# A change to a kernel

A Trainium2 kernel in raw Bass. Each change is traced through the code before it is run; then its result is given, and at the end why.

## The inputs

From the reference program:

~~~python
D_MODEL = 1024
BATCH = 1
SEQ = 256
DEPTH = 2
GDN_HEADS = 4
GDN_DK = 128
GDN_DV = 128
CONV_WIDTH = 4
GDN_CHUNK = 64
ATT_HEADS = 4
ATT_DH = 128
IDX_HEADS = 4
IDX_DH = 64
TOPK_MAX = 256
Q_BLOCK = 128
GLA_HEADS = 4
GLA_DK = D_MODEL // 2 // GLA_HEADS
GLA_DV = D_MODEL // GLA_HEADS
GLA_RANK = 16
GLA_TAU = 16.0
GLA_CHUNK = 64
N_GROUPS = 4
EXPERTS_PER_GROUP = 8
N_EXPERTS = N_GROUPS * EXPERTS_PER_GROUP
TOP_K_EXPERTS = 2
D_EXPERT = 512
MOE_BLOCK = 128
ROPE_THETA = 10000.0
EPS = 1e-6
GDN_QK = GDN_HEADS * GDN_DK
GDN_V = GDN_HEADS * GDN_DV
ATT_W = ATT_HEADS * ATT_DH
EVEN_SPLITS = [GDN_QK, GDN_QK, GDN_V, GDN_V, GDN_HEADS, GDN_HEADS,
               ATT_W, ATT_W, ATT_W, IDX_HEADS * IDX_DH, IDX_DH, IDX_HEADS]
EVEN_IN = int(sum(EVEN_SPLITS))
EVEN_MIX = GDN_V + ATT_W
ODD_SPLITS = [GLA_HEADS * GLA_DK, GLA_HEADS * GLA_DK, GLA_HEADS * GLA_DV,
              GLA_HEADS * GLA_DV, GLA_RANK]
ODD_IN = int(sum(ODD_SPLITS))
ODD_MIX = GLA_HEADS * GLA_DV
def setup_inputs(seed=0):
    out = dict(first_inputs(seed))
    for name, value in second_inputs(seed + 1).items():
        if name != "x":
            out[name + "_2"] = value
    return out
def setup_inputs(seed=0):
    import zlib
    import numpy as np
    out = dict(_drawn_inputs(seed))
    spreads = {}
    factors = {'norm_mix': 3.481,
     'norm_ffn': 2.97,
     'gdn_dt_bias': 8.0,
     'gdn_out_norm': 7.42,
     'gla_b_gate2': 4.635,
     'gla_out_norm': 8.0,
     'router_group_b': 8.0,
     'router_exp_b': 6.865,
     'hawk_norm_2': 6.181,
     'hawk_gate_a_b_2': 8.0,
     'hawk_gate_x_b_2': 8.0,
     'hawk_mem_norm_2': 8.0,
     'nsa_norm_2': 8.0,
     'nsa_pe_k_2': 8.0,
     'nsa_pe_v_2': 12.903,
     'nsa_mem_norm_2': 8.0,
     'final_norm_2': 7.961}
    for name, (base, spread) in spreads.items():
        noise = np.random.default_rng([zlib.crc32(name.encode()), seed]).standard_normal(out[name].shape)
        drawn = base * np.exp(spread * noise) if base else spread * noise
        out[name] = jnp.asarray(drawn.astype(out[name].dtype))
    for name, factor in factors.items():
        out[name] = (out[name] * factor).astype(out[name].dtype)
    return out
~~~

## The kernel

This version passes the check below. Parts that the changes do not touch are left out, as marked.

~~~python
from contextlib import ExitStack
import numpy as np
import concourse.bass as bass
from concourse import mybir
F32 = mybir.dt.float32
I32 = mybir.dt.int32
U32 = mybir.dt.uint32
ALU = mybir.AluOpType
ACT = mybir.ActivationFunctionType
AX = mybir.AxisListType
P = 128
T = 256
TT = T // P
D = 1024
KD = D // P
# ... lines 16 to 25 left out
EXPERTS = 32
GROUPS = 4
PER_GROUP = EXPERTS // GROUPS
# ... lines 29 to 35 stand in the diff
SLOPES_NSA = np.exp2(-8.0 * np.arange(1, 17) / 16).astype(np.float32)
DIL = ((128, 1), (512, 4), (2048, 16))
NSA_H = 16
HD = 64
CMP_BLOCK = 32
# ... lines 41 to 44 left out
C_IDENT = 0
# ... lines 46 to 51 left out
C_IOTA = C_CAUSAL + TT * T
C_INV = C_IOTA + EXPERTS
C_GRP = C_INV + 64 + 32
C_HEAD = C_GRP + EXPERTS
C_ANY = C_HEAD + 8
# ... lines 57 to 63 stand in the diff
def constants():
    a = np.zeros((P, C_END), np.float32)
    r, c = np.arange(P)[:, None], np.arange(P)[None, :]
# ... lines 67 to 73 left out
    d = np.zeros((P, CD_END), np.float32)
    for t in range(TT):
# ... lines 76 to 80 left out
        for n, ok in enumerate(kinds):
            d[:, (n * TT + t) * T:(n * TT + t + 1) * T] = np.where(ok, dist, FAR)
        end = np.arange(NCMP)[None, :] * CMP_STRIDE + CMP_BLOCK - 1
        cd = (i - end).astype(np.float32)
        a[:, C_ANY + t] = (cd >= 0).any(axis=1)
        far = np.where(cd >= 0, cd, FAR).astype(np.float32)
        for h in range(NSA_H):
            at = CD_CMP + ((h % 2) * TT + t) * 128 + (h // 2) * 16
            d[:, at:at + NCMP] = SLOPES_NSA[h] * far
            d[:, at + NCMP] = SLOPES_NSA[h] * np.float32(FAR)
            if t == TT - 1:
                d[:, CD_NSA + h * T:CD_NSA + (h + 1) * T] = SLOPES_NSA[h] * np.where(dist >= 0, dist, FAR).astype(np.float32)
# ... lines 93 to 101 stand in the diff
        a[:, at:at + dim // 2] = 1.0 / (np.float32(ROPE_THETA) ** (np.arange(0, dim, 2, dtype=np.float32) / np.float32(dim)))
    return a, d
class Signal:
    def __init__(self, sem):
        self.sem, self.n, self.start = sem, 0, 0
    def up(self, k=1):
        self.n += k
        return self.sem
    def at(self, k):
        return self.start + k
# ... lines 112 to 138 left out
def program(nc, A, consts, dists, out, last_stage=None):
    with ExitStack() as ctx, ExitStack() as end:
        names = {}
        def sb(stack, name, shape, dt=F32):
            names[name] = names.get(name, 0) + 1
            return stack.enter_context(nc.sbuf_tensor(name if names[name] == 1 else f"{name}_{names[name]}", shape, dt))
        def sem(name):
            return ctx.enter_context(nc.semaphore(name))
# ... lines 147 to 150 left out
        kc = sb(ctx, "kc", [P, C_END])
# ... lines 152 to 157 left out
        bank = [ctx.enter_context(nc.psum_tensor(f"bank{i}", [P, 512], F32)) for i in range(8)]
        expert_out = nc.dram_tensor("expert_out", (EXPERTS * CAP, D), F32, kind="Internal").ap()
        gate_rows = nc.dram_tensor("gate_rows", (2, EXPERTS, T), F32, kind="Internal").ap()
        ident = kc[:, C_IDENT:C_IDENT + P]
        ones = kc[:, C_ONES:C_ONES + P]
        triu = kc[:, C_TRIU:C_TRIU + P]
        def level(n):
            return kc[:, C_LEVEL + n * P:C_LEVEL + (n + 1) * P]
        far_pairs = kc[:, C_FAR:C_FAR + P]
        causal = kc[:, C_CAUSAL:C_CAUSAL + TT * T].rearrange("p (t s) -> p t s", t=TT)
        iota = kc[:, C_IOTA:C_IOTA + EXPERTS]
# ... lines 169 to 174 stand in the diff
            at, rows = where[name]
            return table[:, at + k0:at + (rows if n is None else k0 + n)]
# ... lines 177 to 248 left out
        for half in range(2):
# ... lines 250 to 263 left out
        for half in range(2):
# ... lines 265 to 309 left out
        gates = [memory_kv, sb(st_first, "gates1", [P, 2, D])]
# ... lines 311 to 335 left out
                xn = sb(st, "xn", [P, TT, D])
# ... lines 337 to 487 left out
        def norm_stage(src, gain, shift, dst, load=None, xn=None):
# ... lines 489 to 491 left out
                    xn = sb(st, "xn", [P, TT, D])
# ... lines 493 to 622 left out
        def to_tokens(dst, at=0, n=512, scale=1.0, src_at=0):
            return lambda pair: [(dst[:, t, at:at + n], pair[t][:, src_at:src_at + n], scale) for t in range(TT)]
        def to_channels(dst, m0, scale=1.0):
# ... lines 626 to 648 left out
                        xn = sb(st, "xn", [P, TT, D])
# ... lines 650 to 1126 left out
        def delta_rule(mixed, conv, za, gates, rn):
            U = TT * H
            with ExitStack() as st:
# ... lines 1130 to 1154 left out
                with ExitStack() as st_d:
# ... lines 1156 to 1161 left out
                    products, masked, turned0 = signal("products_ready"), signal("blocks_masked"), signal("tiles_turned")
# ... lines 1163 to 1165 left out
                    zeros_in, start = signal("expert_rows_cleared"), met.n
                    def halves(t):
                        return [t[:, 4 * b:4 * b + 4, :].rearrange("p u i -> p (u i)") for b in range(2)]
                    with Stage(whole, met) as block:
                        @block.gpsimd
                        def _(pool):
                            pool.wait_ge(consts_in.sem, consts_in.n)
                            pool.wait_ge(met.sem, start)
                            zeros = causal[:, 1, 0:P].unsqueeze(1).to_broadcast([P, D // P, P])
                            for n in range(EXPERTS * CAP // P):
                                pool.dma_start(expert_out[n * P:(n + 1) * P, :].rearrange("r (c n) -> r c n", n=P), zeros).then_inc(zeros_in.up(16), 16)
                        @block.scalar
                        def _(act):
                            act.wait_ge(diff.sem, diff.at(1))
                            nc.scalar.activation(decay[:, :, :], decay[:, :, :], ACT.Exp).then_inc(decayed.up(), 1)
                            nc.scalar.activation(egc, gc, ACT.Exp)
                            nc.scalar.activation(kscale, kscale, ACT.Exp)
                            nc.scalar.activation(qg[:, :, :], qg[:, :, :], ACT.Exp)
                            for b in range(2):
                                act.wait_ge(turned0.sem, turned0.at(b + 1))
                                nc.scalar.copy(halves(inv)[b], bank[1 + b][:, :]).then_inc(x_copied.up(), 1)
                            for n in range(1, LEVELS):
                                for b in range(2):
                                    act.wait_ge(x_ready.sem, x_ready.at(2 * (n - 1) + b + 1))
                                    nc.scalar.copy(halves(step)[b], bank[1 + b][:, :]).then_inc(x_copied.up(), 1)
                        @block.vector
                        def _(dve):
                            nc.vector.tensor_copy(wide[:, :, :], g.unsqueeze(2).to_broadcast([P, U, P])).then_inc(g_ready.up(), 1)
# ... lines 1194 to 1206 left out
                            dve.wait_ge(products.sem, products.at(1))
                            for b in range(2):
                                nc.vector.tensor_tensor(halves(lower)[b], bank[3 + b][:, :], halves(decay)[b], ALU.mult).then_inc(vector_steps.up(), 1)
# ... lines 1210 to 1374 left out
        def routing_stage(layer, st, gate_free, routes, parts, gate_halves, mem, plainT):
# ... lines 1376 to 1380 left out
            index = sb(st, "index", [P, TT, 2, 8], U32)
# ... lines 1382 to 1397 left out
            with Stage(whole, met) as block:
# ... lines 1399 to 1465 left out
                def _(dve):
# ... lines 1467 to 1519 left out
                    nc.vector.tensor_reduce(mostf[:, :], bank[5][:, TT * EXPERTS:(TT + 1) * EXPERTS], AX.X, ALU.max)
                    nc.vector.scalar_tensor_tensor(place[:, :, :], iota.unsqueeze(1).to_broadcast([P, TT, EXPERTS]), float(CAP), placed,
# ... lines 1522 to 1529 stand in the diff
                    dve.wait_ge(vector_steps.sem, vector_steps.n)
                    nc.vector.tensor_tensor(spot[:, :], spotf[:, :], empty[:, :], ALU.add)
# ... lines 1532 to 1540 left out
                    nc.vector.tensor_copy(rows[:, :], bank[6][0:EXPERTS, 0:T]).then_inc(rows_ready.up(), 1)
# ... lines 1542 to 1544 left out
        def experts_stage(layer, gates, xn, gain, shift, parts, gate_halves, taken, mem, final_row, final_row_in, next_gain, next_shift):
            c0 = first[f"experts{layer}"]
            PAIRS = EXPERTS // 2
            def layer_signal(name):
                return signal(f"{name}{layer}")
            with ExitStack() as st:
# ... lines 1551 to 1556 left out
                rows = sb(st, "weight_rows", [EXPERTS, T])
                hid_free = layer_signal("hidden_free")
                after_pair = memory_at[layer]
                bounds = sorted(after_pair)
                plainT, lastT = (taken[:, t, :, :].rearrange("p n d -> p (n d)").rearrange("p (k t) -> p k t", t=T) for t in range(TT))
                scaledT = {"hawk": mem[:, :, :].rearrange("p t d -> p (t d)").rearrange("p (k t) -> p k t", t=T), "nsa": lastT} if mem is not None else {}
# ... lines 1563 to 1569 stand in the diff
                gate_in = [layer_signal(f"gate{q}_in_") for q in range(2)]
                silu_done, gated_done = layer_signal("silu_done"), layer_signal("gated_done")
# ... lines 1572 to 1584 stand in the diff
                total_sums, roots, unused = sums[:, 0:2, :], sums[:, 2:4, :], sums[:, 4, 0:1]
                turned_rows = [taken[:, t, 1, :] for t in range(TT)]
                unscaled_rows = [taken[:, t, 0, :] if layer else x[:, t, :] for t in range(TT)]
                x_added, row_scaled, squared = signal("x_added"), signal("keys_scaled"), signal("heads_squared")
# ... lines 1589 to 1603 stand in the diff
                def chunk_of(e, part):
                    return c0 + 3 * e + part + sum(e >= 2 * pair for pair in bounds)
                def spans(first_pair, last_pair):
                    edges = [first_pair, *bounds, last_pair]
                    return list(zip(edges[:-1], edges[1:]))
                def weights(pair, q):
                    return [slot(chunk_of(2 * pair + q, part)) for part in range(3)]
                def weights_in(pe, pair, i, q, part):
                    c = chunk_of(2 * pair + q, part)
                    pe.wait_ge(landed[c % RING].sem, landed_at[c] - 16 * pair + 16 * i)
                for e in range(EXPERTS):
                    for part in range(3):
                        signalled, n = frees_from[part]
                        freed[chunk_of(e, part)] = (signalled.sem, n(e))
# ... lines 1618 to 1621 left out
                values_ready, memory_kept, memory_scaled = signal("memory_values_ready"), signal("memory_kept"), signal("memory_scaled")
                def memory_products(pe, pair, value_bank, key_bank):
# ... lines 1624 to 1628 left out
                    if n:
                        pe.wait_ge(memory_kept.sem, memory_kept.at(2 * n))
# ... lines 1631 to 1681 left out
                def norm_scalar(act):
# ... lines 1683 to 1690 left out
                    nc.scalar.activation(roots[:, 0:1 + layer, :], total_sums[:, 0:1 + layer, :], ACT.Sqrt, scale=1.0 / D).then_inc(root.up(), 1)
# ... lines 1692 to 1699 left out
                with Stage(whole, met) as block:
# ... lines 1701 to 1704 left out
                    def _(pool):
                        pool.wait_ge(met.sem, start)
                        fullest = pool.value_load(most[0:1, 0:1], min_val=0, max_val=T)
                        with pool.If(fullest > CAP):
                            for q in range(2):
                                pool.dma_start(gate_b[:, q, :], gate_rows[layer, q].partition_broadcast(P)).then_inc(gate_in[q].up(16), 16)
                            flat_rows = gate_rows[layer].rearrange("e t -> (e t)")
                            with pool.Fori(0, PAIRS - 1) as i:
                                for q in range(2):
                                    e = 2 * i + q
                                    pool.wait_ge(hid_free.sem, hid_free.start + 2 + FT * (e + 1))
                                    pool.dma_start(gate_b[:, q, :], flat_rows[bass.ds((e + 2) * T, T)].partition_broadcast(P))\
# ... lines 1717 to 1727 stand in the diff
                                for n in range(2):
                                    pool.indirect_dma_start(taken[:, t, n, :], None, expert_out,
                                                            bass.IndirectOffsetOnAxis(ap=row[:, t, n:n + 1], axis=0)).then_inc(taken_in[t].sem, 16)
                    @block.tensor
# ... lines 1732 to 1803 stand in the diff
                            two_experts(0, 0, True)
# ... lines 1805 to 1811 stand in the diff
                            add_late(1)
                        with pe.Else():
                            pe.wait_ge(zeroed.sem, 1)
# ... lines 1815 to 1817 left out
                            def all_tokens(pair, i):
                                for q in range(2):
                                    e = 2 * i + q
                                    w1, w3, w2 = weights(pair, q)
                                    for part in range(2):
                                        weights_in(pe, pair, i, q, part)
                                    for f in range(FT):
                                        pe.wait_ge(hid_free.sem, hid_free.start + FT * e + f + 1)
# ... lines 1826 to 1829 left out
                                        last.then_inc(hid_ready.sem, 1)
                                    weights_in(pe, pair, i, q, 2)
                                    for f in range(FT):
                                        pe.wait_ge(hid_free.sem, hid_free.start + 2 + FT * e + f + 1)
                                        for t in range(TT):
                                            for half in range(2):
                                                last = nc.tensor.matmul(y[t][half][:, :], hid[:, f, t * P:(t + 1) * P],
                                                                        w2[:, f, half * 512:(half + 1) * 512], start=False, stop=False,
                                                                        skip_group_check=True)
# ... lines 1839 to 1848 left out
                            last.then_inc(summed.sem, 1)
                            pe.wait_ge(sum_steps.sem, 2 * TT)
# ... lines 1851 to 1855 left out
                    def _(act):
# ... lines 1857 to 1859 left out
                        with act.If(fullest > CAP):
                            act.wait_ge(signals["gate_rows_stored"].sem, signals["gate_rows_stored"].n)
                            def all_tokens(i):
                                for q in range(2):
                                    for f in range(FT):
                                        u = FT * (2 * i + q) + f
                                        act.wait_ge(hid_ready.sem, hid_ready.start + u + 1)
                                        act.wait_ge(hid_free.sem, hid_free.start + u + 1)
                                        nc.scalar.activation(act_h[:, f % 2, :], bank[f % 2][:, 0:T], ACT.Silu).then_inc(silu_done.sem, 1)
# ... lines 1869 to 1874 left out
                                    all_tokens(i)
# ... lines 1876 to 1895 stand in the diff
                            for a, b in spans(1, PAIRS - 1):
                                if a in after_pair:
# ... lines 1898 to 1908 stand in the diff
                    def _(dve):
                        fullest = dve.value_load(most[0:1, 0:1], min_val=0, max_val=T)
                        with dve.If(fullest > CAP):
                            nc.vector.memset(zero[:, :], 0.0).then_inc(zeroed.sem, 1)
                            with dve.Fori(0, PAIRS) as i:
                                for q in range(2):
                                    dve.wait_ge(gate_in[q].sem, 16 * (i + 1))
                                    for f in range(FT):
                                        u = FT * (2 * i + q) + f
                                        dve.wait_ge(hid_ready.sem, hid_ready.start + u + 1)
                                        nc.vector.tensor_tensor(gated[:, f % 2, :], bank[2 + f % 2][:, 0:T], gate_b[:, q, :], ALU.mult)\
                                            .then_inc(gated_done.sem, 1)
                                        dve.wait_ge(gated_done.sem, u + 1)
                                        dve.wait_ge(silu_done.sem, u + 1)
                                        nc.vector.tensor_tensor(hid[:, f, :], gated[:, f % 2, :], act_h[:, f % 2, :], ALU.mult).then_inc(hid_free.sem, 1)
                            dve.wait_ge(summed.sem, 1)
                            for t in range(TT):
                                for half in range(2):
                                    cols = slice(half * 512, (half + 1) * 512)
                                    nc.vector.tensor_tensor(taken[:, t, 0, cols], y[t][half][:, :], gates[:, 1, cols], ALU.mult).then_inc(sum_steps.up(), 1)
                            dve.wait_ge(sum_steps.sem, sum_steps.n)
                            nc.vector.tensor_tensor(x[:, :, :], x[:, :, :], taken[:, :, 0, :], ALU.add).then_inc(x_added.sem, TT)
                        with dve.Else():
                            def find_members(e, q):
                                shape = [P, TT, CAP]
# ... lines 1934 to 1944 stand in the diff
                            def add_rows(t):
                                dve.wait_ge(taken_in[t].sem, 16 * 2)
                                for n in range(2):
                                    nc.vector.scalar_tensor_tensor(x[:, t, :], taken[:, t, n, :], gains[:, t, n:n + 1], x[:, t, :],
                                                                   ALU.mult, ALU.add).then_inc(merge_steps.up(), 1)
                                    dve.wait_ge(merge_steps.sem, merge_steps.n)
                            def two_experts(i, peeled, closing=False):
                                for q in range(2):
                                    e = 2 * i + q
                                    if closing and q == 0:
                                        dve.wait_ge(member_ready.sem, EXPERTS)
                                        for late_q in range(2):
# ... lines 1957 to 1977 stand in the diff
                            find_members(1, 1)
                            own_tokens(0, 0)
                            dve.wait_ge(gate_ready.sem, 1)
                            two_experts(0, True)
                            with dve.Fori(1, PAIRS - 1) as i:
# ... lines 1983 to 1992 stand in the diff
        def gla_mixer(mixed):
            DV = D // H
# ... lines 1995 to 1998 left out
            sums = gates[0][:, :, :].rearrange("p a (b n) -> p a b n", b=2)
            with ExitStack() as st:
# ... lines 2001 to 2020 left out
                gate_ready, row_in, squared = signal("silu_gate_ready"), signal("gain_row_in"), signal("heads_squared")
# ... lines 2022 to 2025 left out
                def live(a, n, second):
                    s = 1 << n
                    cols = slice(s, 2 * s) if second else slice(0, s)
                    return a[:, :, :].rearrange("p h (m s) -> p (h m) s", s=2 * s)[:, :, cols]
                with Stage(whole, met) as block:
# ... lines 2031 to 2034 left out
                    def _(pe):
                        def channels(j, m0, m1):
# ... lines 2037 to 2039 left out
                            for m in range(m0, m1):
                                rows = min(P, n - m * P)
# ... lines 2042 to 2053 left out
                        def scores(n):
                            pe.wait_ge(scaled.sem, scaled.at(n + 1))
                            qn, kn = qs[n % 2], ks[n % 2]
                            if n < SMALL:
# ... lines 2058 to 2060 left out
                                for u in range(2 * H):
                                    cols = slice((u // H) * P, (u // H + 1) * P)
                                    last = nc.tensor.matmul(bank[b0 + u // H][:, (u % H) * P:(u % H + 1) * P], kn[:, u % H, cols], qn[:, u % H, cols],
                                                            start=True, stop=True)
                            elif n < LEVELS:
# ... lines 2066 to 2068 left out
                                for u in range(2 * H):
                                    for j0 in range(0, P, 2 * s):
                                        rows = max(s, 32)
# ... lines 2072 to 2320 left out
                                    nc.vector.tensor_tensor(stat[:, w % 3, 0:m, 2], stat[:, w % 3, 0:m, 2], units[w]["gates"],
                                                            ALU.mult).then_inc(vector_steps.up(), 1)
# ... lines 2323 to 2479 left out
        def hawk_layer():
            G = len(DIL)
# ... lines 2482 to 2529 left out
        def nsa_layer():
            G = 2
# ... lines 2532 to 2731 left out
                                step(nc.vector.tensor_tensor(w, w, units[u]["gates"], ALU.mult))
# ... lines 2733 to 2803 left out
        def compress(rows, w2k, w2v, cmp_kT, cmp_v):
# ... lines 2805 to 2807 left out
            G, STEPS = 2, CMP_BLOCK // 2
# ... lines 2809 to 2910 left out
~~~

## The check

Each version is built for the chip and then run in the instruction-level simulator with its race detector on. The run must end, and the outputs must be finite and agree with the reference within bounds. A version can fail by a data race, a semaphore race, a deadlock, NaN or inf, wrong values, a read of memory that it has not written, or a refusal by the build. The simulator fills memory that was never written with NaN and refuses most reads of bytes that still belong to an earlier tile.

## Change 1, to the kernel above

~~~diff
--- before.py
+++ after.py
@@ -29,7 +29,8 @@
 FE = 512
 FT = FE // P
 LEVELS = 7
-CAP = 64
+CAP = 32
+NQ = P // CAP
 GLA_TAU = 16.0
 ROPE_THETA = 10000.0
 SLOPES_DIL = np.exp2(-8.0 * np.arange(1, 13) / 12).astype(np.float32)
@@ -57,7 +58,8 @@
 C_SLOT = C_ANY + TT
 C_FAR = C_SLOT + CAP
 C_SPOT = C_FAR + P
-C_END = C_SPOT + 2
+C_FOLD = C_SPOT + 2
+C_END = C_FOLD + CAP
 CD_NSA = 3 * TT * T
 CD_CMP = CD_NSA + 16 * T
 CD_END = CD_CMP + TT * 16 * 16
@@ -93,9 +95,10 @@
     a[:, C_HEAD:C_HEAD + 8] = np.arange(P)[:, None] // 16 == (np.arange(8)[None, :] % 2) * 4 + np.arange(8)[None, :] // 2
     a[:, C_FAR:C_FAR + P] = r // 16 < c // 16
     a[::32, C_PICK] = 1.0
-    a[:, C_SPOT] = 2 * (np.arange(P) % CAP) + np.arange(P) // CAP
+    a[:, C_SPOT] = NQ * (np.arange(P) % CAP) + np.arange(P) // CAP
     a[:, C_SPOT + 1] = np.arange(P) % CAP
     a[:, C_SLOT:C_SLOT + CAP] = 1 + np.arange(CAP)
+    a[:, C_FOLD:C_FOLD + CAP] = r % CAP == np.arange(CAP)[None, :]
     a[:, C_IOTA:C_IOTA + EXPERTS] = np.arange(EXPERTS)
     a[:, C_GRP:C_GRP + EXPERTS] = np.arange(EXPERTS) // PER_GROUP
     for at, dim in ((C_INV, 128), (C_INV + 64, IDX_DH)):
@@ -169,6 +172,7 @@
         group_of = kc[:, C_GRP:C_GRP + EXPERTS]
         pick = kc[:, C_PICK:C_PICK + 1]
         slot_number = kc[:, C_SLOT:C_SLOT + CAP]
+        fold = kc[:, C_FOLD:C_FOLD + CAP]
         head_of = kc[:, C_HEAD:C_HEAD + 8]
         def col(name, k0=0, n=None):
             table, where = (colA, COL_A) if name in COL_A else (colB, COL_B)
@@ -1522,8 +1526,8 @@
                                                    ALU.mult, ALU.add).then_inc(vector_steps.up(), 1)
                     dve.wait_ge(vector_steps.sem, vector_steps.n)
                     nc.vector.tensor_copy(most[:, :], mostf[:, :])
-                    nc.vector.tensor_scalar(spotf[:, :], iota, float(2 * CAP), kc[:, C_SPOT:C_SPOT + 1], ALU.mult, ALU.add)
-                    nc.vector.tensor_scalar(empty[:, :], bank[5][:, TT * EXPERTS:(TT + 1) * EXPERTS], kc[:, C_SPOT + 1:C_SPOT + 2], float(4 * EXPERTS * CAP),
+                    nc.vector.tensor_scalar(spotf[:, :], iota, float(NQ * CAP), kc[:, C_SPOT:C_SPOT + 1], ALU.mult, ALU.add)
+                    nc.vector.tensor_scalar(empty[:, :], bank[5][:, TT * EXPERTS:(TT + 1) * EXPERTS], kc[:, C_SPOT + 1:C_SPOT + 2], float(2 * NQ * EXPERTS * CAP),
                                             ALU.is_le, ALU.mult)
                     nc.vector.tensor_tensor(choice[:, :, 0:2, :], choice[:, :, 0:2, :], place[:, :, :].unsqueeze(2).to_broadcast([P, TT, 2, EXPERTS]),
                                             ALU.mult).then_inc(vector_steps.up(), 1)
@@ -1563,7 +1567,7 @@
                 with ExitStack() as st_r:
                     routing_stage(layer, st_r, hid_free, (gains, slots, row, most, spot, late_w, rows), parts, gate_halves, mem, plainT)
                 hid_ready, y_done = layer_signal("hidden_ready"), layer_signal("expert_out_ready")
-                room = sb(st, "hidden_room", [P, 3840])
+                room = sb(st, "hidden_room", [P, 3072])
                 gate_b, act_h, gated = (room[:, 512 * n:512 * (n + 1)].rearrange("p (q t) -> p q t", q=2) for n in range(3))
                 hid = room[:, 1536:2560].rearrange("p (f t) -> p f t", f=FT)
                 zero = room[:, 2560:3072]
@@ -1572,13 +1576,15 @@
                 zeroed, summed, sum_steps = layer_signal("zero_ready"), layer_signal("experts_summed"), layer_signal("sum_steps")
                 y = [[bank[4 + 2 * t + half] for half in range(2)] for t in range(TT)]
                 member = sb(st, "member", [P, 2, TT, CAP])
-                own_rows = room[:, 0:512]
-                own = room[:, 512:1536].rearrange("p (q c h s) -> p q c h s", q=2, c=KD // 2, h=2)
-                own_silu = room[:, 1536:2048].rearrange("p (q f) -> p q f", q=2)
-                own_hid = room[:, 2048:2304]
-                own_hidT = room[:, 2304:2816].rearrange("p (q f s) -> p q f s", q=2, f=FT)
-                own_y = room[:, 2816:3840].rearrange("p (q n) -> p q n", q=2)
-                gate_h = sb(st, "gate_halves", [P, 512])
+                QC = D // NQ
+                own_rows = room[:, 0:QC]
+                own = room[:, 256:768].rearrange("p (q c h s) -> p q c h s", q=2, c=KD // NQ, h=NQ)
+                own_up = room[:, 768:1280]
+                own_side = room[:, 1280:1792]
+                own_silu = room[:, 1792:1920]
+                own_hidT = room[:, 1920:2176].rearrange("p (q f s) -> p q f s", q=2, f=FT)
+                own_y = room[:, 2176:2688].rearrange("p (q n) -> p q n", q=2)
+                gate_h = sb(st, "gate_quarters", [P, QC])
                 late = sb(st, "late_member", [P, 2, TT, CAP])
                 lateT = sb(st, "late_memberT", [P, 2, T])
                 sums = sb(st, "stat", [P, 5, TT])
@@ -1589,15 +1595,16 @@
                 squares, root, inverse = signal("mean_square_ready"), signal("root_ready"), signal("norm_inverse_ready")
                 normed, tiles_turned = signal("normed"), signal("tiles_turned")
                 late_ready, late_turned, lateT_ready = layer_signal("late_member_ready"), layer_signal("late_member_turned"), layer_signal("late_memberT_ready")
-                gate_ready, late_sum = layer_signal("gate_halves_ready"), layer_signal("late_experts_summed")
-                total = [[bank[0], bank[1]], [bank[7], bank[2]]]
+                gate_ready, late_sum = zeroed, summed
+                total = bank[0:NQ]
                 member_ready, sorted_out, rows_copied = layer_signal("member_ready"), layer_signal("tokens_sorted"), layer_signal("own_rows_copied")
                 rows_turned, own_scaled, own_ready = layer_signal("own_rows_turned"), layer_signal("own_tokens_scaled"), layer_signal("own_tokens_ready")
-                own_silu_done, own_hid_done = silu_done, gated_done
-                hid_turned, hidT_ready = layer_signal("own_hidden_turned"), layer_signal("own_hiddenT_ready")
+                own_silu_done, hidT_ready = silu_done, gated_done
+                up_ready, up_copied, side_copied = layer_signal("own_up_ready"), layer_signal("own_up_copied"), layer_signal("own_side_copied")
+                up_turned, side_turned = layer_signal("own_up_turned"), layer_signal("own_side_turned")
                 y_copied, merge_steps = layer_signal("own_out_copied"), layer_signal("merge_steps")
                 taken_in = [layer_signal(f"rows{t}_taken_") for t in range(TT)]
-                y_stored = [layer_signal(f"own_out{q}_stored_") for q in range(2)]
+                y_stored = gate_in
                 start = met.n
                 frees_from = [(hid_ready, lambda e: hid_ready.start + FT * (e + 1)), (hid_ready, lambda e: hid_ready.start + FT * (e + 1)),
                               (y_done, lambda e: y_done.start + e + 1)]
@@ -1717,11 +1724,11 @@
                                         .then_inc(gate_in[q].sem, 16)
                         with pool.Else():
                             pool.wait_ge(signals["expert_rows_cleared"].sem, signals["expert_rows_cleared"].n)
-                            spots = expert_out.rearrange("r (h n) -> (r h) n", h=2)
+                            spots = expert_out.rearrange("r (h n) -> (r h) n", h=NQ)
                             for e in range(EXPERTS - 2):
                                 pool.wait_ge(y_copied.sem, e + 1)
                                 pool.indirect_dma_start(spots, bass.IndirectOffsetOnAxis(ap=spot[:, e:e + 1], axis=0), own_y[:, e % 2, :], None,
-                                                        bounds_check=2 * EXPERTS * CAP - 1, oob_is_err=False).then_inc(y_stored[e % 2].sem, 16)
+                                                        bounds_check=NQ * EXPERTS * CAP - 1, oob_is_err=False).then_inc(y_stored[e % 2].sem, 16)
                             for q in range(2):
                                 pool.wait_ge(y_stored[q].sem, 16 * (PAIRS - 1))
                             for t in range(TT):
@@ -1732,72 +1739,74 @@
                     def _(pe):
                         fullest = pe.value_load(most[0:1, 0:1], min_val=0, max_val=T)
                         with pe.If(fullest <= CAP):
-                            halves = [slice(0, CAP), slice(CAP, 2 * CAP)]
+                            quarters = [slice(h * CAP, (h + 1) * CAP) for h in range(NQ)]
                             def sort_tokens(e, q):
                                 pe.wait_ge(member_ready.sem, e + 1)
                                 for t in range(TT):
-                                    for half in range(2):
-                                        last = nc.tensor.matmul(bank[0][halves[half], :], member[:, q, t, :],
-                                                                xn[:, t, half * 512:(half + 1) * 512], start=(t == 0), stop=(t == TT - 1))
+                                    for h in range(NQ):
+                                        last = nc.tensor.matmul(bank[0][quarters[h], 0:QC], member[:, q, t, :],
+                                                                xn[:, t, h * QC:(h + 1) * QC], start=(t == 0), stop=(t == TT - 1))
                                 last.then_inc(sorted_out.sem, 1)
                             def turn_tokens(e):
                                 pe.wait_ge(rows_copied.sem, e + 1)
-                                for c in range(KD // 2):
+                                for c in range(KD // NQ):
                                     last = nc.tensor.transpose(bank[1][:, c * P:(c + 1) * P], own_rows[:, c * P:(c + 1) * P], ident)
                                 last.then_inc(rows_turned.sem, 1)
+                            def products(dst, q, w):
+                                for k in range(KD):
+                                    last = nc.tensor.matmul(dst[quarters[k % NQ], :], own[:, q, k % 2, k // 2, :], w[:, k, :], start=(k < NQ), stop=(k >= KD - NQ))
+                                return last
+                            def turn_hidden(dst, rows):
+                                for f in range(FT):
+                                    last = nc.tensor.matmul(dst[:, f * CAP:(f + 1) * CAP], rows[:, f::FT], fold, start=True, stop=True)
+                                return last
                             def add_late(q):
                                 pe.wait_ge(lateT_ready.sem, 1)
                                 pe.wait_ge(y_copied.sem, EXPERTS - 1 + q)
                                 for t in range(TT):
-                                    for half in range(2):
-                                        last = nc.tensor.matmul(total[t][half][:, :], lateT[halves[half], q, t * P:(t + 1) * P], own_y[halves[half], q, :],
-                                                                start=(q == 0), stop=(q == 1))
-                                        if q == 1:
-                                            last.then_inc(late_sum.sem, 1)
+                                    for h in range(NQ):
+                                        last = nc.tensor.matmul(total[h][:, t * QC:(t + 1) * QC], lateT[quarters[h], q, t * P:(t + 1) * P],
+                                                                own_y[quarters[h], q, :], start=(q == 0 and t == 0), stop=(q == 1 and t == TT - 1),
+                                                                skip_group_check=True)
+                                if q == 1:
+                                    last.then_inc(late_sum.sem, 1)
                             def two_experts(pair, i, peeled, closing=False):
                                 for q in range(2):
                                     e = 2 * i + q
                                     w1, w3, w2 = weights(pair, q)
                                     pe.wait_ge(own_ready.sem, e + 1)
-                                    for part, w in enumerate((w1, w3)):
-                                        weights_in(pe, pair, i, q, part)
-                                        for k in range(KD):
-                                            for half in range(2):
-                                                cols = slice(half * FE // 2, (half + 1) * FE // 2)
-                                                last = nc.tensor.matmul(bank[2 + q][halves[half], part * FE // 2:(part + 1) * FE // 2],
-                                                                        own[:, q, k % 4, k // 4, :], w[:, k, cols],
-                                                                        start=(k == 0), stop=(k == KD - 1))
-                                    last.then_inc(hid_ready.sem, FT)
+                                    weights_in(pe, pair, i, q, 0)
+                                    products(bank[2], q, w1).then_inc(up_ready.sem, 1)
                                     if not closing or q == 0:
                                         sort_tokens(e + 1, 1 - q)
+                                    weights_in(pe, pair, i, q, 1)
+                                    products(bank[3], q, w3).then_inc(hid_ready.sem, FT)
+                                    pe.wait_ge(up_copied.sem, e + 1)
+                                    turn_hidden(bank[4], own_up).then_inc(up_turned.sem, 1)
+                                    if not closing or q == 0:
+                                        turn_tokens(e + 1)
+                                    pe.wait_ge(side_copied.sem, e + 1)
+                                    if closing and q == 1:
+                                        pe.wait_ge(lateT_ready.sem, 1)
+                                    turn_hidden(bank[7], own_side).then_inc(side_turned.sem, 1)
+                                    if closing and q == 1:
+                                        add_late(0)
+                                    weights_in(pe, pair, i, q, 2)
+                                    pe.wait_ge(hidT_ready.sem, e + 1)
                                     if closing and q == 0:
                                         pe.wait_ge(late_ready.sem, 1)
-                                        if bounds:
-                                            pe.wait_ge(memory_kept.sem, memory_kept.at(2 * len(bounds)))
                                         for late_q in range(2):
                                             for t in range(TT):
-                                                for half in range(2):
+                                                for h in range(NQ):
                                                     cols = slice(late_q * T + t * P, late_q * T + (t + 1) * P)
-                                                    last = nc.tensor.matmul(bank[7][halves[half], cols], late[:, late_q, t, :], ident, start=True, stop=True)
+                                                    last = nc.tensor.matmul(bank[7][quarters[h], cols], late[:, late_q, t, :], ident, start=True, stop=True)
                                         last.then_inc(late_turned.sem, 1)
-                                    pe.wait_ge(own_hid_done.sem, e + 1)
-                                    if closing and q == 1:
-                                        add_late(0)
-                                    for f in range(FT):
-                                        for half in range(2):
-                                            last = nc.tensor.matmul(bank[4][halves[half], f * CAP:(f + 1) * CAP], own_hid[:, f::FT],
-                                                                    ident[:, halves[half]], start=True, stop=True)
-                                    last.then_inc(hid_turned.sem, 1)
-                                    if not closing or q == 0:
-                                        turn_tokens(e + 1)
-                                    weights_in(pe, pair, i, q, 2)
-                                    pe.wait_ge(hidT_ready.sem, e + 1)
                                     if not peeled:
                                         pe.wait_ge(y_copied.sem, e - 1)
                                     for f in range(FT):
-                                        for half in range(2):
-                                            last = nc.tensor.matmul(bank[5 + q][halves[half], :], own_hidT[:, q, f, :],
-                                                                    w2[:, f, half * 512:(half + 1) * 512], start=(f == 0), stop=(f == FT - 1))
+                                        for h in range(NQ):
+                                            last = nc.tensor.matmul(bank[5 + q][quarters[h], 0:QC], own_hidT[:, q, f, :],
+                                                                    w2[:, f, h * QC:(h + 1) * QC], start=(f == 0), stop=(f == FT - 1))
                                     last.then_inc(y_done.sem, 1)
                             sort_tokens(0, 0)
                             turn_tokens(0)
@@ -1805,7 +1814,7 @@
                             for a, b in spans(1, PAIRS - 1):
                                 if a in after_pair:
                                     memory_products(pe, a, bank[0], bank[7])
-                                    pe.wait_ge(memory_kept.sem, memory_kept.at(2 * bounds.index(a) + 1))
+                                    pe.wait_ge(memory_kept.sem, memory_kept.at(2 * bounds.index(a) + 2))
                                 with pe.Fori(a, b) as i:
                                     two_experts(a, i, False)
                             two_experts(PAIRS - 1, PAIRS - 1, False, True)
@@ -1876,20 +1885,24 @@
                         with act.Else():
                             def copy_rows(e):
                                 act.wait_ge(sorted_out.sem, e + 1)
-                                nc.scalar.copy(own_rows[:, :], bank[0][:, :]).then_inc(rows_copied.sem, 1)
-                            def hidden(e, q):
-                                act.wait_ge(hid_ready.sem, FT * (e + 1))
-                                nc.scalar.activation(own_silu[:, q, :], bank[2 + q][:, 0:FE // 2], ACT.Silu).then_inc(own_silu_done.sem, 1)
+                                nc.scalar.copy(own_rows[:, :], bank[0][:, 0:QC]).then_inc(rows_copied.sem, 1)
+                            def copy_up(e):
+                                act.wait_ge(up_ready.sem, e + 1)
+                                nc.scalar.copy(own_up[:, :], bank[2][:, :]).then_inc(up_copied.sem, 1)
+                            def silu_up(e):
+                                act.wait_ge(up_turned.sem, e + 1)
+                                nc.scalar.activation(own_silu[:, :], bank[4][:, 0:P], ACT.Silu).then_inc(own_silu_done.sem, 1)
                             copy_rows(0)
-                            for half in range(2):
-                                rows = slice(half * CAP, (half + 1) * CAP)
-                                ins = nc.scalar.copy(gate_h[rows, :], gates[rows, 1, half * 512:(half + 1) * 512])
+                            for h in range(NQ):
+                                rows = slice(h * CAP, (h + 1) * CAP)
+                                ins = nc.scalar.copy(gate_h[rows, :], gates[rows, 1, h * QC:(h + 1) * QC])
                             ins.then_inc(gate_ready.sem, 1)
                             def two_experts(i):
                                 for q in range(2):
                                     e = 2 * i + q
-                                    hidden(e, q)
+                                    copy_up(e)
                                     copy_rows(e + 1)
+                                    silu_up(e)
                             two_experts(0)
                             for name in after_pair.values():
                                 scale_memory(act, name)
@@ -1898,11 +1911,13 @@
                                     keep_memory(act, a, bank[0], bank[7])
                                 with act.Fori(a, b) as i:
                                     two_experts(i)
-                            hidden(EXPERTS - 2, 0)
+                            copy_up(EXPERTS - 2)
                             copy_rows(EXPERTS - 1)
+                            silu_up(EXPERTS - 2)
                             act.wait_ge(late_turned.sem, 1)
                             nc.scalar.copy(lateT[:, :, :].rearrange("p q t -> p (q t)"), bank[7][:, :]).then_inc(lateT_ready.sem, 1)
-                            hidden(EXPERTS - 1, 1)
+                            copy_up(EXPERTS - 1)
+                            silu_up(EXPERTS - 1)
                         nc.scalar.activation(unused, ones[:, 0:1], ACT.Sqrt)
                         norm_scalar(act)
                     @block.vector
@@ -1934,11 +1949,11 @@
                                 nc.vector.tensor_tensor(member[:, q], slots[:, :, bass.ds(e, 1)].to_broadcast(shape),
                                                         slot_number.unsqueeze(1).to_broadcast(shape), ALU.is_equal).then_inc(member_ready.sem, 1)
                             def own_tokens(e, q):
-                                tiles = [P, KD // 2, 2, CAP]
+                                tiles = [P, KD // NQ, NQ, CAP]
                                 def tile_columns(a):
-                                    return a.rearrange("p (h c) -> p c h", h=2).unsqueeze(3).to_broadcast(tiles)
+                                    return a.rearrange("p (h c) -> p c h", h=NQ).unsqueeze(3).to_broadcast(tiles)
                                 dve.wait_ge(rows_turned.sem, e + 1)
-                                nc.vector.tensor_tensor(own[:, q], bank[1][:, :].rearrange("p (c h s) -> p c h s", c=KD // 2, h=2),
+                                nc.vector.tensor_tensor(own[:, q], bank[1][:, 0:QC].rearrange("p (c h s) -> p c h s", c=KD // NQ, h=NQ),
                                                         tile_columns(gain), ALU.mult).then_inc(own_scaled.sem, 1)
                                 dve.wait_ge(own_scaled.sem, e + 1)
                                 nc.vector.tensor_tensor(own[:, q], own[:, q], tile_columns(shift), ALU.add).then_inc(own_ready.sem, 1)
@@ -1957,21 +1972,21 @@
                                             ins = nc.vector.tensor_tensor(late[:, late_q], member[:, late_q], late_w[:, :, late_q:late_q + 1].to_broadcast([P, TT, CAP]),
                                                                           ALU.mult)
                                         ins.then_inc(late_ready.sem, 1)
+                                    dve.wait_ge(hid_ready.sem, FT * (e + 1))
+                                    nc.vector.tensor_copy(own_side[:, :], bank[3][:, :]).then_inc(side_copied.sem, 1)
                                     dve.wait_ge(own_silu_done.sem, e + 1)
-                                    nc.vector.tensor_tensor(own_hid[:, :], bank[2 + q][:, FE // 2:], own_silu[:, q, :],
-                                                            ALU.mult).then_inc(own_hid_done.sem, 1)
-                                    dve.wait_ge(hid_turned.sem, e + 1)
-                                    nc.vector.tensor_copy(own_hidT[:, q].rearrange("p f s -> p (f s)"),
-                                                          bank[4][:, 0:FE // 2]).then_inc(hidT_ready.sem, 1)
-                                    if closing and q == 1:
-                                        for t in range(TT):
-                                            add_rows(t)
-                                    else:
+                                    dve.wait_ge(side_turned.sem, e + 1)
+                                    nc.vector.tensor_tensor(own_hidT[:, q].rearrange("p f s -> p (f s)"), bank[7][:, 0:P], own_silu[:, :],
+                                                            ALU.mult).then_inc(hidT_ready.sem, 1)
+                                    if not closing or q == 0:
                                         own_tokens(e + 1, 1 - q)
                                     dve.wait_ge(y_done.sem, e + 1)
                                     if not peeled:
                                         dve.wait_ge(y_stored[q].sem, 16 * i)
-                                    nc.vector.tensor_tensor(own_y[:, q, :], bank[5 + q][:, :], gate_h[:, :], ALU.mult).then_inc(y_copied.sem, 1)
+                                    nc.vector.tensor_tensor(own_y[:, q, :], bank[5 + q][:, 0:QC], gate_h[:, :], ALU.mult).then_inc(y_copied.sem, 1)
+                                    if closing and q == 1:
+                                        for t in range(TT):
+                                            add_rows(t)
                                     if not closing:
                                         find_members(e + 2, q)
                             find_members(0, 0)
@@ -1983,10 +1998,10 @@
                                 two_experts(i, False)
                             two_experts(PAIRS - 1, False, True)
                             for t in range(TT):
-                                for half in range(2):
-                                    xs = x[:, t, half * 512:(half + 1) * 512]
-                                    dve.wait_ge(late_sum.sem, 2 * t + half + 1)
-                                    ins = nc.vector.tensor_tensor(xs, xs, total[t][half][:, :], ALU.add)
+                                for h in range(NQ):
+                                    xs = x[:, t, h * QC:(h + 1) * QC]
+                                    dve.wait_ge(late_sum.sem, 1)
+                                    ins = nc.vector.tensor_tensor(xs, xs, total[h][:, t * QC:(t + 1) * QC], ALU.add)
                                 ins.then_inc(x_added.sem, 1)
                         x_added.n += TT
                         norm_vector(dve)
~~~

### Trace

1. Hunks in order.
- CAP 64 to 32, NQ = 4.
- Constants: C_FOLD of 32 columns, C_SPOT values, table fill, view `fold`.
- Routing: `spotf` and `empty` scales.
- `hidden_room` 3840 to 3072 floats; new views of it; `gate_h` is now [P,256].
- Semaphore aliases: gate_ready=zeroed, late_sum=summed, hidT_ready=gated_done, y_stored=gate_in. New: up_ready, up_copied, side_copied, up_turned, side_turned. `total` = banks 0-3.
- Pool: scatter rows are quarters.
- PE: quarter outputs, `products`, `turn_hidden`, late work reordered, boundary wait +2.
- ACT: `copy_up`, `silu_up`, four gate copies.
- DVE: side copy, product from bank 7, `add_rows` moved, final sums.

2. Constants. C_SLOT shrinks by 32 and C_FOLD adds 32, so C_END keeps its value. `fold[r,j]` is 1 where r%32 == j, written in `constants()`, with `r` of shape [128,1]. Resolved.

3. Scatter indices. Partition p holds slot p%32, quarter p//32. `spotf` = e·128 + 4(p%32) + p//32, which is row (e·32+slot)·4+quarter of the `(r h) n` view. The largest is 31·128+127 = 4095, equal to `bounds_check`. An empty slot adds 2·4·32·32 = 8192 and falls outside. Expert rows 1024/128 give 8 clearing DMAs.

4. Room views: own_rows 0-256; own 256-768 (2·2·4·32 = 512); own_up 768-1280; own_side 1280-1792; own_silu 1792-1920; own_hidT 1920-2176 (2·4·32); own_y 2176-2688. None overlaps. The dense branch needs up to 3072 for `zero`, which still fits. All altered tiles shrink or stay.

5. Arithmetic layout. Sorting puts token s, columns 256h..256h+255, at partition 32h+s. After the two transposes, bank 1 column c·128+32h+s holds column 256h+128c+p of `xn`, so chunk k = 2h+c. `own[:, q, k % 2, k // 2, :]` agrees, and `tile_columns` indexes the gain as h·2+c.
`products` sends k and k+4 to quarter k%4: k=0 starts quarter 0, k=4 stops it. Each has 32 partitions and 512 columns, one bank. Do the four starts clear each other? The Trainium skill's PSUM page says that the cleared region is the bank times the quadrants written, so they do not.
Each quarter holds a partial sum. `rows[:, f::FT]` transposed times `fold` adds the four quarters and gives hidden unit 4p+f at partition p. The old code gave 4(64·half+j)+f, the same mapping, so `w2[:, f]` still matches. SiLU comes after the fold, as it must.

6. Is PSUM reuse ordered, for expert e to e+1?
- Bank 2: ACT reads it; PE passed `up_copied >= e+1`.
- Bank 3: DVE reads it; PE passed `side_copied >= e+1`.
- Bank 4: ACT's SiLU reads it. DVE waits `own_silu_done >= e+1` before hidT_ready, and PE waits hidT_ready before the y products.
- Bank 7: DVE's product reads it before that same hidT_ready.
- Bank 0: `turn_tokens` waits rows_copied before the next sort. Bank 1: own_ready is waited.
- Banks 5+q: `y_copied >= e-1` covers expert e-2.

7. Single SBUF buffers. `own_up`: ACT's next `copy_up` follows `silu_up(e)`, which waits `up_turned >= e+1`, after PE's read. `own_side`: DVE passed `side_turned >= e+1`. `own_silu`: `silu_up(e+1)` needs up_turned e+2, issued after PE passed hidT_ready e+1, hence after DVE's read. `own[1-q]`: rewritten after DVE's `hid_ready >= 4(e+1)`, past expert e-1. `own_rows`: `turn_tokens(e)` precedes `sort_tokens(e+1)` on PE, whose matmuls complete in program order, and ACT waits that sort. `own_hidT[q]` follows y_done of e-2.

8. Can the chain stall? Expert 0: PE w1, sort 1, w3. ACT does copy_up(0), copy_rows(1), then silu_up(0). PE needs up_copied 1, turns, needs rows_copied 2, turns tokens 1, needs side_copied 1 (DVE after hid_ready 4), turns side. DVE gets silu_done 1 and side_turned 1 and raises hidT_ready. PE runs y; DVE does own_tokens(1), then the y copy. At e=14 the same counts are 15, with y_copied 13 and y_stored 16·7, which experts 0..12 supplied. No cycle.

9. Weight ring: w1 and w3 are freed at hid_ready 4(e+1), after both products; w2 at y_done. The `hid_ready` increment stays FT.

10. Memory boundary. `memory_products` takes banks 0 and 7. Bank 7 is now overwritten in the first expert that follows. Could that overtake the key copy? The wait became `2 * bounds.index(a) + 2`, both increments, before the loop. The old total `2 * len(bounds)` shows two per boundary. ACT runs `keep_memory` before its own loop, so completion there needs nothing from the later experts on ACT. The body of `keep_memory` is left out. The removed closing wait is thereby covered.

11. Closing, e=30. PE passes hidT_ready 31 (DVE has read bank 7), waits late_ready, and writes four quarter copies of each late transpose into bank 7. ACT has done silu_up(30), waits late_turned, copies lateT, then copy_up(31). For e=31, PE waits lateT_ready before overwriting bank 7. `add_late(0)` waits y_copied 31, supplied by DVE's e=30 copy, whose y_stored[0] wait of 240 is met by experts 0..28 (15 scatters). Banks 0-3 are then drained: rows_copied 32, own_ready 32, up_copied 32, side_copied 32 have all been passed.

12. `add_late`: four row tiles of K=32. Different row tiles of one tiling mode may not write one bank and quadrant unordered; tile h writes only bank h. For bank h, q=0,t=0 starts; t=1 finds clear bits and overwrites; q=1 adds to both halves. Correct under the skill's written-bits rule. The sole late_sum increment is on the last matmul, and matmuls end in program order, so DVE's wait for 1 covers all four banks.

13. Does moving `add_rows` after y_copied 32 lock Pool? Pool stores only e<30 and gathers after y_stored 240 on both, independent of the final copy. `add_late(1)` gets y_copied 32 sooner. No cycle. `merge_steps` still orders the x updates ahead of the final sums.

14. Aliased semaphores. zeroed and summed have their other producers and consumers in the dense branch only; all engines test the same `fullest`. silu_done and gated_done likewise. gate_in: the next scatter on a parity needs y_copied, which needs the previous y_stored, so only one DMA per semaphore is in flight. Net semaphores fall by one per layer.

15. Operand legality. Starts 0/32/64/96 with 32 partitions are the tile positions named by the tensor page. ACT's gate copies use matching partitions; only the last increments, and ACT is FIFO. DVE's product takes one PSUM input and one SBUF input. Gate columns h·256+n match own_y.

16. Routing load. Whether some expert exceeds 32 tokens cannot be formed here. Then the dense branch runs, whose printed lines are unchanged and whose room fits.

17. Weighing. No fault stands. The riskiest new access is bank 7, shared by memory keys, side turns and late transposes; it is closed by the +2 wait, hidT_ready and lateT_ready. Residual doubt lies in unseen lines and the dense branch. The forecast is a pass.

Verdict before the run: it passes the check (chance of passing: 86 in 100).

### Result

The version passed the check. It also gave the right result on a Trainium2 chip.

## Why change 1 passed

A near version failed with a data race:

~~~text
PsumBankConflict: PSUM bank conflict (core 0): PE WRITE(bank0) and the earlier PE WRITE(bank0) both use PSUM bank 0, partitions 0-31, and nothing orders them: the earlier instruction is PE instruction #2382 and engine PE is only synchronized with PE instructions through #2373. PSUM collision: two Tensor Engine matmuls from different row tiles (stationary operands at SBUF partitions 0 and 32, tiling mode 32x128) write the same PSUM bank quadrant (partitions 0-127 and 0-127) without ordering. The PE array runs different row tiles of one tiling mode concurrently; on trn2 this is NRT error 1004 (PSUM_COLLISION) at 4 or more fp32 columns per matmul and silently wrong sums at 1-2 columns.
[cut]
~~~

From that version to this one (the hunks that bear on the fault; 2 others are left out):

~~~diff
--- before.py
+++ after.py
@@ -1596,5 +1597,5 @@
                 late_ready, late_turned, lateT_ready = layer_signal("late_member_ready"), layer_signal("late_member_turned"), layer_signal("late_memberT_ready")
                 gate_ready, late_sum = zeroed, summed
-                total = [[bank[0], bank[1]], [bank[2], bank[3]]]
+                total = bank[0:NQ]
                 member_ready, sorted_out, rows_copied = layer_signal("member_ready"), layer_signal("tokens_sorted"), layer_signal("own_rows_copied")
                 rows_turned, own_scaled, own_ready = layer_signal("own_rows_turned"), layer_signal("own_tokens_scaled"), layer_signal("own_tokens_ready")
@@ -1763,8 +1764,9 @@
                                 pe.wait_ge(lateT_ready.sem, 1)
                                 pe.wait_ge(y_copied.sem, EXPERTS - 1 + q)
-                                for h in (0, 2, 1, 3):
-                                    for t in range(TT):
-                                        last = nc.tensor.matmul(total[t][h // 2][:, (h % 2) * QC:(h % 2 + 1) * QC], lateT[quarters[h], q, t * P:(t + 1) * P],
-                                                                own_y[quarters[h], q, :], start=(q == 0), stop=(q == 1))
+                                for t in range(TT):
+                                    for h in range(NQ):
+                                        last = nc.tensor.matmul(total[h][:, t * QC:(t + 1) * QC], lateT[quarters[h], q, t * P:(t + 1) * P],
+                                                                own_y[quarters[h], q, :], start=(q == 0 and t == 0), stop=(q == 1 and t == TT - 1),
+                                                                skip_group_check=True)
                                 if q == 1:
                                     last.then_inc(late_sum.sem, 1)
@@ -1997,8 +1999,8 @@
                             two_experts(PAIRS - 1, False, True)
                             for t in range(TT):
-                                for half in range(2):
-                                    xs = x[:, t, half * 512:(half + 1) * 512]
+                                for h in range(NQ):
+                                    xs = x[:, t, h * QC:(h + 1) * QC]
                                     dve.wait_ge(late_sum.sem, 1)
-                                    ins = nc.vector.tensor_tensor(xs, xs, total[t][half][:, :], ALU.add)
+                                    ins = nc.vector.tensor_tensor(xs, xs, total[h][:, t * QC:(t + 1) * QC], ALU.add)
                                 ins.then_inc(x_added.sem, 1)
                         x_added.n += TT
~~~

The place most easily broken is `add_late`. Its stationary operands `lateT[quarters[h], ...]` start at partitions 0, 32, 64 and 96, so they are four row tiles of K=32, each writing 128 PSUM partitions. The Trainium skill's PSUM rule decides: different row tiles may not access one bank at once, and software must prevent it; the message states the same. `total = bank[0:NQ]` with `total[h][:, t * QC:(t + 1) * QC]` gives row tile h bank h alone.

The near version wrote `total[t][h // 2]`. Quarters 0 and 1 of t=0 then shared bank 0, and only the order `(0, 2, 1, 3)` separated them. The message reports PE writes to bank 0 from stationary partitions 0 and 32 that nothing orders; in the printed lines only `h=0` and `h=1` at t=0 write bank 0 from those partitions, in one `add_late` call. Spacing the matmuls is not synchronization.

Sharing by t instead of h needs one more line: `start=(q == 0 and t == 0)` clears the bank's written-bits once, so t=1 overwrites clear columns and q=1 adds. In the near version `start=(q == 0)` would let quarter 1's start clear quarter 0's bits, so q=1 would overwrite quarter 0's q=0 sum (inferred; the printed message reports only the race). The final loop reads `total[h]` in the new layout.

The trace in hindsight. The forecast was right. Step 12 decided it: "tile h writes only bank h", with the single start per bank. Recounted and confirmed: 4095 as the largest spot, 8192 for an empty slot, 240 from 15 scatters, net one semaphore fewer per layer. Step 10 rested on the left-out body of `keep_memory`, and step 15 on ACT's FIFO queue for the four gate copies that share one increment. The pass is consistent with the `memory_kept` wait being enough. It does not by itself show which branch each layer took. The near version's message comes from `add_late`, so that run took the `fullest <= CAP` branch in at least one layer; step 16's doubt about the dense branch stays open. Step 17 called bank 7 the riskiest access; the near run shows that `add_late`'s banks were the sharper edge.

To carry over. When a matmul is split into more row tiles of one tiling mode (stationary slices at different 32-partition starts), check that no two of them write one PSUM bank and quadrant unless a wait or an explicit drain orders their writes, and that column ranges sharing a bank and quadrant use at most one `start` when their accumulation groups are open at the same time.
